# Transformer block: attention, gated recurrence, product-key routing and expert layer

A Trainium2 kernel in raw Bass, and a series of changes to it. Each change is traced through the code, then its result is given.

The kernel runs its stages one after another: projections, banded attention, a gated recurrence, an output projection, product-key routing, a gate table and an expert layer. Within a stage each engine runs its own instruction stream, and semaphores carry every order between engines. In `recur` every engine except the sync engine loops over the 8 heads: Pool builds `gaps`, the Scalar engine exponentiates them into `decays`, the Vector engine forms `halves`, and the Tensor engine multiplies them into `g_bank`, over `LEVELS = 7` levels with two buffers each. The transposed `k_out` and the values give the chunk states, and `o_bank` collects each head's output before it is copied to `mix`. The semaphores count up over all heads, so a wait such as `LEVELS * h + l + 1` names one level of one head.

## The inputs

The reference program's inputs, by name, type and shape:

~~~text
x: float32 [1, 512, 2048]
meta_tokens: float32 [16, 2048]
hgrn_lb_logits: float32 [2, 1024]
ln_mix_g: float32 [1, 2048]
w_in: float32 [1, 2048, 5632]
q_norm_g: float32 [1, 128]
k_norm_g: float32 [1, 128]
attn_sinks: float32 [1, 8]
hgrn_norm_g: float32 [1, 1024]
w_out: float32 [1, 2048, 2048]
ln_ffn_g: float32 [1, 2048]
peer_w_q: float32 [1, 2048, 2048]
peer_sub_keys: float32 [1, 8, 2, 128, 128]
peer_u: float32 [1, 16384, 2048]
peer_v: float32 [1, 16384, 2048]
~~~

## The kernel

This version passes the check below. Parts that the changes do not touch are left out, as marked.

~~~python
from contextlib import ExitStack
import numpy as np
import concourse.bass as bass
from concourse import mybir
ALU = mybir.AluOpType
ACT = mybir.ActivationFunctionType
AX = mybir.AxisListType
F32 = mybir.dt.float32
F32R = mybir.dt.float32r
U32 = mybir.dt.uint32
U8 = mybir.dt.uint8
P = 128
D = 2048
DC = D // P
T = 512
TB = T // P
M = 16
L = M + T
HD = 128
QH, KVH = 8, 2
GROUP = QH // KVH
RH = 8
ROPE = 32
HALF = ROPE // 2
EPS = 1e-6
SCALE = HD ** -0.5
BAND = 2 * P
KEYS = M + BAND
NEG = -1e30
LEVELS = 7
PH, NK, TOPK = 8, 128, 16
PC = 512
KB = 1024
BASE = 16512
class Count:
    def __init__(self, eng, sem):
        self.eng, self.sem, self.n, self.reg, self.per = eng, sem, 0, None, 0
    def up(self, ins):
        ins.then_inc(self.sem, 1)
        self.n += 1
    def link(self, ins):
        self.up(ins)
        self.wait()
    def wait(self):
        self.eng.wait_ge(self.sem, self.n if self.reg is None else self.reg * self.per + self.n)
    def enter(self, reg, per):
        self.reg, self.per, self.start = reg, per, self.n
    def leave(self, trips):
        assert self.n - self.start == self.per, (self.n - self.start, self.per)
        self.n = self.start + trips * self.per
        self.reg = None
class Place:
    def __init__(self, nc):
        self.nc = nc
    def __call__(self, name, shape, dtype, kb):
        off = BASE + int(round(kb * KB))
        assert off % 4 == 0
        return self.nc.alloc_sbuf_tensor_at(name, shape, dtype, offset=off)
def inverse_root(dve, link, out, square, root, spare):
    link(dve.reciprocal(out, root))
    link(dve.tensor_tensor(spare, out, out, ALU.mult))
    link(dve.tensor_tensor(spare, spare, square, ALU.mult))
    link(dve.tensor_scalar(spare, spare, -0.5, 1.5, ALU.mult, ALU.add))
    link(dve.tensor_tensor(out, out, spare, ALU.mult))
def norm_rows(nc, tag, tiles, gain, parts, ident, place, kb, first_loads=None, more_loads=None,
# ... lines 66 to 68 left out
    with ExitStack() as ctx:
        def sem(name):
            return ctx.enter_context(nc.semaphore(f"{tag}_{name}"))
# ... lines 72 to 79 left out
        banks = [ctx.enter_context(nc.psum_tensor(f"{tag}_bank{b}", [P, 4, P], F32)) for b in range(4)]
# ... lines 81 to 83 left out
        def _(sp):
            if first_loads:
                first_loads(sp)
            for i, (rows, m, col, src) in enumerate(tiles):
                if src is not None:
                    sp.dma_start(rows, src).then_inc(loaded[i], 16)
            if more_loads:
                more_loads(sp)
# ... lines 92 to 109 left out
        @block.gpsimd
        def _(pool):
            for i, (rows, m, col, src) in enumerate(tiles):
                for g in range(groups):
                    k = i * groups + g
                    pool.wait_ge(high, k + 1)
                    pool.tensor_tensor(lo[:, 4 * g:4 * g + 4, col:col + m], whole[:, k % 4, :, 0:m],
                                       hi[:, 4 * g:4 * g + 4, col:col + m].bitcast(F32),
                                       ALU.subtract).then_inc(low, 1)
# ... lines 119 to 166 left out
SPAN = 2
STEPS = DC // SPAN
RAW = 4
class Stream:
    def __init__(self, nc, tag, place, kb, src):
        self.src = src
        self.raw = place(f"{tag}_raw", [P, RAW, SPAN, PC], F32, kb)
        self.hi = place(f"{tag}_hi", [P, 2, SPAN, PC], F32R, kb + 16)
        self.lo = place(f"{tag}_lo", [P, 2, SPAN, PC], F32R, kb + 24)
        self.loaded = [nc.alloc_semaphore(f"{tag}_loaded{i}") for i in range(RAW)]
        self.high, self.low, self.used = (nc.alloc_semaphore(f"{tag}_{name}")
                                          for name in ("high", "low", "used"))
    def load(self, sp, p, g, ahead=False):
        if not ahead:
            sp.wait_ge(self.low, p * STEPS + (g - RAW + 1))
        sp.dma_start(self.raw[:, g % RAW], self.src[p, :, g * SPAN:(g + 1) * SPAN, :])\
            .then_inc(self.loaded[g % RAW], 16)
    def load_start(self, sp):
        for g in range(RAW):
            self.load(sp, 0, g, ahead=True)
    def load_rest(self, sp, pieces):
        for g in range(RAW, STEPS):
            self.load(sp, 0, g)
        with sp.Fori(1, pieces) as p:
            for g in range(STEPS):
                self.load(sp, p, g)
    def split_high(self, act, p, g):
        act.wait_ge(self.loaded[g % RAW], p * (16 * STEPS // RAW) + 16 * (g // RAW + 1))
        act.wait_ge(self.used, p * STEPS + (g + 1))
        act.copy(self.hi[:, g % 2], self.raw[:, g % RAW]).then_inc(self.high, 1)
    def split_low(self, eng, p, g):
        eng.wait_ge(self.high, p * STEPS + (g + 1))
        eng.tensor_tensor(self.lo[:, g % 2], self.raw[:, g % RAW], self.hi[:, g % 2].bitcast(F32),
                          ALU.subtract).then_inc(self.low, 1)
    def split_low_all(self, eng, pieces):
        with eng.Fori(0, pieces) as p:
            for g in range(STEPS):
                self.split_low(eng, p, g)
    def start_free(self, pe):
        pe.sem_inc(self.used, 2)
    def await_step(self, pe, p, g):
        pe.wait_ge(self.low, p * STEPS + (g + 1))
    def release(self, ins):
        ins.then_inc(self.used, 1)
    def await_piece(self, eng, p):
        eng.wait_ge(self.used, p * STEPS + (STEPS + 2))
    def parts(self, g, c):
        return self.hi[:, g % 2, c], self.lo[:, g % 2, c]
def product(pe, out, left, right, first, last):
    pe.matmul(out, left[0], right[0], start=first, stop=False)
    pe.matmul(out, left[1], right[0], start=False, stop=False)
    return pe.matmul(out, left[0], right[1], start=False, stop=last)
META_PIECES, PLAIN_PIECES, TURNED_PIECES = 3, 4, 4
NAT_PIECES = META_PIECES + PLAIN_PIECES
PIECES = NAT_PIECES + TURNED_PIECES
ORDER = [2, 7, 8, 0, 1, 9, 10, 3, 4, 5, 6]
KV_PIECE, HI_PIECE, Q_PIECE, HG_PIECE = 0, 1, 3, 5
def project(nc, stream, hn, nat, nat_meta, turned):
    with ExitStack() as ctx:
        def sem(name):
            return ctx.enter_context(nc.semaphore(f"proj_{name}"))
        unit_done = sem("unit_done")
        even_free, odd_free, meta_free = sem("even_free"), sem("odd_free"), sem("meta_free")
        banks = [ctx.enter_context(nc.psum_tensor(f"proj_bank{b}", [P, PC], F32)) for b in range(4)]
        meta_bank = [ctx.enter_context(nc.psum_tensor(f"proj_meta{b}", [P, PC], F32))
                     for b in range(4)]
        block = ctx.enter_context(nc.Block())
        def halves(tokens, c):
            return [part[:, c, tokens] for part in hn]
        def tile(tb):
            return slice(M + tb * P, M + (tb + 1) * P)
        @block.sync
        def _(sp):
            stream.load_rest(sp, PIECES)
        @block.gpsimd
        def _(pool):
            stream.split_low_all(pool, PIECES)
        @block.tensor
        def _(pe):
            stream.start_free(pe)
            def bank_wait(p, b):
                pe.wait_ge((even_free, odd_free)[b % 2], p * 2 + (b // 2 + 1))
# ... lines 249 to 302 left out
        def _(act):
            act.sem_inc(odd_free, 2)
            act.sem_inc(meta_free, 1)
            def await_bank(p, b):
                if b == 1:
                    act.wait_ge(unit_done, p * 3 + 2)
                else:
                    stream.await_piece(act, p)
            def empty_natural(p, with_meta):
                for tb in (1, 3):
                    await_bank(p, tb)
                    act.copy(nat[:, p, tb, :], banks[tb][:, :]).then_inc(odd_free, 1)
                if with_meta:
                    act.copy(nat_meta[:, p, :], meta_bank[0][0:M, :]).then_inc(meta_free, 1)
            def empty_turned(p):
                for cb in (1, 3):
                    await_bank(p, cb)
                    act.copy(turned[:, p * 4 + (cb - 4 * NAT_PIECES), M:L], banks[cb][:, :])\
                        .then_inc(odd_free, 1)
                for cb in range(4):
                    last = act.copy(turned[:, p * 4 + (cb - 4 * NAT_PIECES), 0:M],
                                    meta_bank[cb][:, 0:M])
                last.then_inc(meta_free, 1)
            def run(first, end, empty):
                with act.Fori(first, end) as p:
                    for g in range(1, STEPS):
                        stream.split_high(act, p, g)
                    stream.split_high(act, p + 1, 0)
                    empty(p)
# ... lines 332 to 337 left out
            empty_turned(PIECES - 1)
def pl(start, count):
    return bass.ds(start, count)
def attend(nc, place, kb, nat, nat_meta, mix, cst):
    units = GROUP * TB
    qk = GROUP + 1
    with ExitStack() as ctx:
        def sem(name):
            return ctx.enter_context(nc.semaphore(f"att_{name}"))
        def bank(name, shape):
            return ctx.enter_context(nc.psum_tensor(f"att_{name}", shape, F32))
# ... lines 349 to 373 left out
        def heads(u):
            return u // TB, u % TB
        @block.scalar
        def _(act):
            with act.Fori(0, KVH) as g:
# ... lines 379 to 388 left out
                for k in range(qk):
                    act.wait_ge(turned, g * qk + k + 1)
                    if k == 0:
                        act.wait_ge(out_done, g * units)
                    if k < GROUP:
                        act.copy(qT[:, k, :], prep_bank[k % 2][:, :, :].rearrange("p t d -> p (t d)"))\
# ... lines 395 to 398 left out
                for s in range(units + 1):
# ... lines 400 to 410 left out
                    if s:
                        u = s - 1
                        act.wait_ge(probs_turned, g * units + u + 1)
                        if u >= 2:
                            act.wait_ge(out_done, g * units + u - 1)
                        act.copy(probsT_meta[:, u % 2, :], t_bank[u % 2][0:M, 2, :])
                        lo = 0 if u % TB else 1
# ... lines 418 to 420 left out
        def _(dve):
# ... lines 422 to 426 left out
            with dve.Fori(0, KVH) as g:
# ... lines 428 to 461 left out
                dve.wait_ge(turned, g * qk + qk)
                dve.wait_ge(out_done, g * units)
                dve.tensor_copy(kT[:, 0:M], t_bank[0][:, 0, 0:M]).then_inc(key_out, 1)
                for s in range(units + 2):
# ... lines 466 to 486 left out
                    if s >= 2:
                        u = s - 2
                        h, n = heads(u)
                        dve.wait_ge(out_done, g * units + u + 1)
                        dve.tensor_scalar(mix[:, n, pl(g * (GROUP * HD) + h * HD, HD)],
                                          o_bank[u % 2][:, :], inv[:, u:u + 1], None, ALU.mult)\
# ... lines 493 to 495 left out
        def _(pe):
            ident = cst["ident"]
            with pe.Fori(0, KVH) as g:
# ... lines 499 to 511 left out
                for s in range(units + 2):
# ... lines 513 to 539 left out
                    if s >= 2:
# ... lines 541 to 551 left out
                        pe.matmul(o_bank[b][:, :], probsT_meta[:, b, :],
                                  nat_meta[:, KV_PIECE, value], start=False, stop=True)\
                            .then_inc(out_done, 1)
PREP_LINKS = 2 + 5 + 1 + 3 + 2 * 3
def rotate(dve, link, x1, x2, a, b, cos, sin):
    dve.tensor_tensor(a, x1, sin, ALU.mult)
    link(dve.tensor_tensor(b, x2, sin, ALU.mult))
    dve.tensor_tensor(x1, x1, cos, ALU.mult)
    link(dve.tensor_tensor(x2, x2, cos, ALU.mult))
    dve.tensor_tensor(x1, x1, b, ALU.subtract)
    link(dve.tensor_tensor(x2, x2, a, ALU.add))
def recur(nc, place, kb, nat, nat_meta, turned, mix, cst, stream):
    grams = LEVELS + 1
    with ExitStack() as ctx:
        def sem(name):
            return ctx.enter_context(nc.semaphore(f"rec_{name}"))
        def bank(name, shape):
            return ctx.enter_context(nc.psum_tensor(f"rec_{name}", shape, F32))
        keys = place("rec_keys", [P, RH, L], F32, kb)
        logs = place("rec_logs", [P, RH, L], F32, kb + 16.5)
        gaps = place("rec_gaps", [P, 2, T], F32, kb + 33)
        decays = place("rec_decays", [P, 2, T], F32, kb + 37)
        halves = place("rec_halves", [P, 2, T], F32, kb + 41)
        scores = place("rec_scores", [P, TB, P], F32, kb + 45)
        q_in = place("rec_q_in", [P, T], F32, kb + 47)
        k_out = place("rec_k_out", [P, L], F32, kb + 49)
        gap_out = place("rec_gap_out", [P, L], F32, kb + 51.5)
        k_now = place("rec_k_now", [P, T], F32, kb + 54)
        grown = place("rec_grown", [P, T], F32, kb + 56)
        k_outT = place("rec_k_outT", [P, TB, HD], F32, kb + 58)
        state = place("rec_state", [P, TB, HD], F32, kb + 60)
        lb = place("rec_lb", [P, 2, RH], F32, kb + 62)
        diff = place("rec_diff", [P, RH], F32, kb + 62.25)
        stat = place("rec_stat", [P, 4, TB * RH], F32, kb + 62.5)
        query, gate = turned[:, 0:RH, :], turned[:, RH:2 * RH, :]
        apart, bounded = sem("apart"), sem("bounded")
        opened, logged, bounds, summed = sem("opened"), sem("logged"), sem("bounds"), sem("summed")
        gap_ready, decay_ready, half_ready = sem("gap_ready"), sem("decay_ready"), sem("half_ready")
        gram_done, gram_out, copied = sem("gram_done"), sem("gram_out"), sem("k_now_copied")
        out_gap, edge_ready = sem("out_gap"), sem("edge_ready")
        in_out_ready, k_turned, k_turned_out = sem("in_out"), sem("k_turned"), sem("k_turned_out")
        update_done, state_ready = sem("update_done"), sem("state_ready")
        out_done, out_copied, mix_ready = sem("out_done"), sem("out_copied"), sem("mix_ready")
        squared, meaned, rooted, silu = sem("squared"), sem("meaned"), sem("rooted"), sem("silu")
        waited = sem("waited")
        g_bank = [bank(f"g{b}", [P, TB, P]) for b in range(2)]
        k_bank, u_bank = bank("k", [P, TB, P]), bank("u", [P, TB, HD])
        o_bank = bank("o", [P, TB, HD])
        block = ctx.enter_context(nc.Block())
        def value(h, c):
            return nat[:, h // 4 + HI_PIECE, c, pl((h % 4) * HD, HD)]
        def split(ap, l):
            return ap.rearrange("p (n s m) -> p n s m", s=2, m=P >> (l + 1))
        @block.sync
        def _(sp):
            sp.wait_ge(squared, 1)
            stream.load_start(sp)
        @block.gpsimd
        def _(pool):
            pool.wait_ge(logged, 1)
            pool.wait_ge(summed, 1)
            with pool.Fori(0, RH) as h:
                b_real = logs[:, h, M:L]
                def gap(l):
                    m = P >> (l + 1)
                    b, d = split(b_real, l), split(gaps[:, l % 2, :], l)
                    edge = b[:, :, 0, m - 1:m].to_broadcast([P, T // (2 * m), m])
                    if l >= 2:
                        pool.wait_ge(decay_ready, LEVELS * h + l - 1)
                    elif l == 0:
                        pool.wait_ge(decay_ready, LEVELS * h)
                    pool.tensor_tensor(d[:, :, 0, :], edge, b[:, :, 0, :], ALU.subtract)
                    pool.tensor_tensor(d[:, :, 1, :], b[:, :, 1, :], edge, ALU.subtract)\
                        .then_inc(gap_ready, 1)
                gap(0)
                gap(1)
                pool.wait_ge(gram_done, grams * h)
                pool.tensor_copy(k_now[:, :], keys[:, h, M:L]).then_inc(copied, 1)
                for l in range(2, LEVELS):
                    gap(l)
        @block.scalar
        def _(act):
            act.wait_ge(apart, 1)
            act.activation(lb[:, 0, :], diff[:, :], ACT.Sigmoid)
            act.activation(lb[:, 1, :], diff[:, :], ACT.Sigmoid, scale=-1.0).then_inc(bounded, 1)
            act.activation(logs[:, :, :], query, ACT.Sigmoid).then_inc(opened, 1)
            act.activation(keys[:, :, :], gate, ACT.Sigmoid, scale=-1.0).then_inc(opened, 1)
            act.wait_ge(opened, 2)
            act.activation(gate, gate, ACT.Sigmoid).then_inc(opened, 1)
            act.wait_ge(bounds, 1)
            act.activation(gate, gate, ACT.Ln).then_inc(logged, 1)
            act.wait_ge(summed, 1)
            with act.Fori(0, RH) as h:
                act.wait_ge(in_out_ready, 2 * h)
                act.activation(grown[:, :], logs[:, h, M:L], ACT.Exp).then_inc(edge_ready, 1)
                act.wait_ge(out_gap, h + 1)
                act.wait_ge(edge_ready, 2 * h + 1)
                act.wait_ge(k_turned, h)
                act.activation(k_out[:, :], gap_out[:, :], ACT.Exp).then_inc(edge_ready, 1)
                for l in range(LEVELS):
                    b = l % 2
                    act.wait_ge(gap_ready, LEVELS * h + l + 1)
                    if l >= 2:
                        act.wait_ge(half_ready, LEVELS * h + l - 1)
                    act.activation(decays[:, b, :], gaps[:, b, :], ACT.Exp)\
                        .then_inc(decay_ready, 1)
                    if l == 1:
                        act.wait_ge(k_turned, h + 1)
                        act.copy(k_outT[:, 0:TB - 1, :], k_bank[:, 0:TB - 1, :])
                        act.copy(k_outT[0:M, TB - 1, :], k_bank[0:M, TB - 1, :])\
                            .then_inc(k_turned_out, 1)
                act.wait_ge(out_done, h + 1)
                act.copy(mix[:, :, pl(h * HD + QH * HD, HD)], o_bank[:, :, :]).then_inc(out_copied, 1)
            act.wait_ge(out_copied, RH)
            act.activation(logs_as_squares(logs), mix[:, :, QH * HD:], ACT.Square).then_inc(squared, 1)
            act.activation(keys_as_gates(keys), hg_view(nat), ACT.Sigmoid).then_inc(silu, 1)
            act.wait_ge(meaned, 1)
            act.activation(stat[:, 2, :], stat[:, 1, :], ACT.Sqrt).then_inc(rooted, 1)
        @block.tensor
        def _(pe):
            ident = cst["ident"]
            with pe.Fori(0, RH) as h:
                pe.wait_ge(copied, h + 1)
                pe.wait_ge(gram_out, grams * h)
                for c in range(TB):
                    last = pe.matmul(g_bank[0][:, c, :], k_now[:, c * P:(c + 1) * P],
                                     query[:, h, pl(M + c * P, P)], start=True, stop=True)
                last.then_inc(gram_done, 1)
                pe.wait_ge(in_out_ready, 2 * h + 2)
                for c in range(TB - 1):
                    pe.transpose(k_bank[:, c, :], k_out[:, M + c * P:M + (c + 1) * P], ident[:, :])
                pe.transpose(k_bank[0:M, TB - 1, :], k_out[:, 0:M], ident[:, :])\
                    .then_inc(k_turned, 1)
                for l in range(LEVELS):
                    b = (l + 1) % 2
                    pe.wait_ge(half_ready, LEVELS * h + l + 1)
                    if l:
                        pe.wait_ge(gram_out, grams * h + l)
                    tile = halves[:, l % 2, :]
                    for c in range(TB):
                        part = tile[:, c * P:(c + 1) * P]
                        last = pe.matmul(g_bank[b][:, c, :], part, part, start=True, stop=True)
                    last.then_inc(gram_done, 1)
                    if l == 2:
                        pe.wait_ge(k_turned_out, h + 1)
                        for c in range(TB - 1):
                            pe.matmul(u_bank[:, c, :], k_outT[:, c, :], value(h, c),
                                      start=True, stop=True)
                        pe.matmul(u_bank[:, TB - 1, :], k_outT[0:M, TB - 1, :],
                                  nat_meta[:, h // 4 + HI_PIECE, pl((h % 4) * HD, HD)],
                                  start=True, stop=True).then_inc(update_done, 1)
                pe.wait_ge(gram_out, grams * (h + 1))
                pe.wait_ge(state_ready, TB * (h + 1))
                pe.wait_ge(out_copied, h)
                for c in range(TB):
                    pe.matmul(o_bank[:, c, :], scores[:, c, :], value(h, c), start=True, stop=False)
                    last = pe.matmul(o_bank[:, c, :], q_in[:, c * P:(c + 1) * P], state[:, c, :],
                                     start=False, stop=True)
                last.then_inc(out_done, 1)
        @block.vector
        def _(dve):
# ... lines 713 to 717 left out
            dve.wait_ge(opened, 3)
            for h in range(RH):
                dve.tensor_scalar(keys[:, h, :], keys[:, h, :], lb[:, 1, h:h + 1], None, ALU.mult)
                last = dve.tensor_scalar(gate[:, h, :], gate[:, h, :], lb[:, 1, h:h + 1],
                                         lb[:, 0, h:h + 1], ALU.mult, ALU.add)
            last.then_inc(bounds, 1)
            dve.wait_ge(logged, 1)
            for h in range(RH):
                last = dve.tensor_tensor_scan(logs[:, h, :], cst["keep"][:, :], gate[:, h, :], 0.0,
                                              ALU.mult, ALU.add)
            last.then_inc(summed, 1)
            dve.wait_ge(summed, 1)
            with dve.Fori(0, RH) as h:
# ... lines 731 to 736 left out
                dve.tensor_tensor(gap_out[:, 0:M], logs[:, h, M - 1:M].to_broadcast([P, M]),
                                  logs[:, h, 0:M], ALU.subtract).then_inc(out_gap, 1)
                def half(l):
                    w, e = split(halves[:, l % 2, :], l), split(decays[:, l % 2, :], l)
                    dve.wait_ge(decay_ready, LEVELS * h + l + 1)
                    if l >= 2:
                        dve.wait_ge(gram_done, grams * h + l)
                    dve.tensor_tensor(w[:, :, 0, :], e[:, :, 0, :],
                                      split(keys[:, h, M:L], l)[:, :, 0, :], ALU.mult)
                    dve.tensor_tensor(w[:, :, 1, :], e[:, :, 1, :],
                                      split(query[:, h, M:L], l)[:, :, 1, :], ALU.mult)\
                        .then_inc(half_ready, 1)
                def pick(l):
                    dve.wait_ge(gram_done, grams * h + l + 2)
                    dve.wait_ge(gram_out, grams * h + l + 1)
                    dve.sem_inc(waited, 1)
                    dve.copy_predicated(
                        scores[:, :, :],
                        cst["level_mask"][:, l, :].unsqueeze(1).to_broadcast([P, TB, P]),
                        g_bank[(l + 1) % 2][:, :, :]).then_inc(gram_out, 1)
                dve.wait_ge(edge_ready, 2 * h + 1)
                dve.wait_ge(out_done, h)
                dve.tensor_tensor(q_in[:, :], grown[:, :], query[:, h, M:L], ALU.mult)\
                    .then_inc(in_out_ready, 1)
                dve.wait_ge(edge_ready, 2 * h + 2)
                dve.tensor_tensor(k_out[:, :], k_out[:, :], keys[:, h, :], ALU.mult)\
                    .then_inc(in_out_ready, 1)
                dve.wait_ge(gram_done, grams * h + 1)
                dve.tensor_tensor(scores[:, :, :], g_bank[0][:, :, :],
                                  cst["ident"][:, :].unsqueeze(1).to_broadcast([P, TB, P]),
                                  ALU.mult).then_inc(gram_out, 1)
                for l in range(LEVELS):
                    half(l)
                    if l:
                        pick(l - 1)
                    if l == 4:
                        dve.wait_ge(update_done, h + 1)
                        dve.tensor_copy(state[:, 0, :], u_bank[:, TB - 1, :])\
                            .then_inc(state_ready, 1)
                        for c in range(TB - 1):
                            dve.wait_ge(state_ready, TB * h + c + 1)
                            dve.scalar_tensor_tensor(state[:, c + 1, :], state[:, c, :],
                                                     grown[:, (c + 1) * P - 1:(c + 1) * P],
                                                     u_bank[:, c, :], ALU.mult, ALU.add)\
                                .then_inc(state_ready, 1)
                pick(LEVELS - 1)
            outs = mix[:, :, QH * HD:].rearrange("p t (h d) -> p t h d", d=HD)
            gates = hg_view(nat)
            squares = logs_as_squares(logs)
# ... lines 786 to 795 left out
            dve.tensor_tensor(gates, gates, keys_as_gates(keys), ALU.mult)
            tail.link(dve.tensor_tensor(outs, outs, stat[:, 3, :].rearrange("p (t h) -> p t h", h=RH)
                                        .unsqueeze(3).to_broadcast([P, TB, RH, HD]), ALU.mult))
            rows = mix[:, :, QH * HD:]
            tail.link(dve.tensor_tensor(rows, rows, cst["hgrn_gain"][:, :].unsqueeze(1)
                                        .to_broadcast([P, TB, RH * HD]), ALU.mult))
            dve.tensor_tensor(rows.rearrange("p t (j c) -> p j t c", c=PC),
                              rows.rearrange("p t (j c) -> p j t c", c=PC), gates, ALU.mult)
def logs_as_squares(logs):
    return logs[:, :, :].rearrange("p h t -> p (h t)")[:, 0:TB * RH * HD]\
        .rearrange("p (t c) -> p t c", t=TB)
def hg_view(nat):
    return nat[:, HG_PIECE:HG_PIECE + 2, :, :]
def keys_as_gates(keys):
    return keys[:, :, :].rearrange("p h t -> p (h t)")[:, 0:TB * RH * HD]\
        .rearrange("p (j t c) -> p j t c", j=2, t=TB)
OUT_PIECES = D // PC
def mix_out(nc, stream, mix, mixT, h, x, cst):
    hi, lo = mixT
    with ExitStack() as ctx:
        def sem(name):
            return ctx.enter_context(nc.semaphore(f"out_{name}"))
        turned, high, low = sem("turned"), sem("high"), sem("low")
        x_loaded, unit_done, added = sem("x_loaded"), sem("unit_done"), sem("added")
        t_bank = [ctx.enter_context(nc.psum_tensor(f"out_t{b}", [P, TB, P], F32)) for b in range(4)]
        banks = [ctx.enter_context(nc.psum_tensor(f"out_bank{b}", [P, PC], F32)) for b in range(4)]
        block = ctx.enter_context(nc.Block())
        @block.sync
        def _(sp):
            sp.wait_ge(turned, DC)
            sp.dma_start(h[:, :, :], x.rearrange("(b p) d -> p b d", p=P)).then_inc(x_loaded, 16)
            stream.load_rest(sp, OUT_PIECES)
        @block.gpsimd
        def _(pool):
            stream.split_low_all(pool, OUT_PIECES)
        @block.tensor
# ... lines 832 to 884 left out
HC = 2 * PH
def route(nc, place, kb, stream, xT, picks, cst):
    with ExitStack() as ctx:
        def sem(name):
            return ctx.enter_context(nc.semaphore(f"route_{name}"))
# ... lines 890 to 904 left out
        chain, scores_used, shifted, exp_done = (sem("chain"), sem("scores_used"), sem("shifted"),
                                                 sem("exp_done"))
        waited = sem("waited")
        q_bank = [ctx.enter_context(nc.psum_tensor(f"route_q{k}", [P, T], F32)) for k in range(4)]
        s_bank = [ctx.enter_context(nc.psum_tensor(f"route_s{k}", [P, TB, NK], F32)) for k in range(4)]
# ... lines 910 to 912 left out
        def _(sp):
            stream.load_rest(sp, pieces)
        @block.gpsimd
        def _(pool):
            stream.split_low_all(pool, pieces)
        @block.tensor
        def _(pe):
            stream.start_free(pe)
            def queries(p, steps, peeled=False):
                for g in steps:
                    stream.await_step(pe, p, g)
# ... lines 924 to 954 left out
        def _(act):
            def empty_queries(p):
                for k in range(4):
                    if k < 3:
                        act.wait_ge(q_done, p * 3 + (k + 1))
                    else:
                        stream.await_piece(act, p)
                    act.copy(qT[:, k, :], q_bank[k][:, :]).then_inc(q_out, 1)
            def empty_scores(p, used=True):
                for k in range(4):
                    act.wait_ge(s_done, p * 4 + (k - 3))
                    if used and k % 2 == 0:
                        act.wait_ge(scores_used, p * 2 + (k // 2 - 3))
                    act.copy(sc[:, k], s_bank[k][:, :, :]).then_inc(s_out, 1)
            stream.split_high(act, 0, 0)
            for g in range(1, STEPS):
# ... lines 971 to 986 left out
        def _(dve):
            count = Count(dve, chain)
            link = count.link
            def take_wait():
                dve.sem_inc(waited, 1)
            def top16(rows, rests, values, places):
                take_wait()
                for part in range(2):
# ... lines 995 to 1007 left out
                    take_wait()
            def head(i, j):
                k, at = 2 * j, i * (2 * TOPK) + j * TOPK
                dve.wait_ge(s_out, i * 4 + (2 * j + 2))
                both = [(c, tb) for c in range(2) for tb in range(TB)]
                top16([sc[:, k + c, tb, :] for c, tb in both], [rest[:, c, tb, :] for c, tb in both],
                      [val[:, c, tb, :] for c, tb in both], [idx[:, c, tb, :] for c, tb in both])
                dve.sem_inc(scores_used, 1)
                dve.tensor_copy(idx_f[:, :, :, :], idx[:, :, :, :])
                link(dve.tensor_tensor(
                    cand[:, :, :].rearrange("p b (i j) -> p b i j", j=TOPK),
                    val[:, 0].unsqueeze(3).to_broadcast([P, TB, TOPK, TOPK]),
                    val[:, 1].unsqueeze(2).to_broadcast([P, TB, TOPK, TOPK]), ALU.add))
                tiles = range(TB)
                top16([cand[:, b, :] for b in tiles], [cand_rest[:, b, :] for b in tiles],
                      [best[:, b, :] for b in tiles], [pos[:, 0, b, :] for b in tiles])
                dve.tensor_copy(picks[2][:, :, pl(at, TOPK)], best[:, :, :])
                dve.tensor_scalar(pos[:, 1], pos[:, 0], 4, None, ALU.logical_shift_right)
                link(dve.tensor_scalar(pos[:, 2], pos[:, 0], TOPK - 1, None, ALU.bitwise_and))
                link(dve.tensor_copy(pos_f[:, :, :, :], pos[:, 1:3]))
                for c in range(2):
                    last = dve.tensor_tensor(
                        hot[:, c].rearrange("p b n r -> p (b n) r"),
                        pos_f[:, c].rearrange("p b n -> p (b n)").unsqueeze(2)
                        .to_broadcast([P, TB * TOPK, TOPK]),
                        cst["iota"][:, 0:TOPK].unsqueeze(1).to_broadcast([P, TB * TOPK, TOPK]),
                        ALU.is_equal)
                link(last)
                for c in range(2):
                    last = dve.tensor_tensor(
                        hot[:, c], hot[:, c],
                        idx_f[:, c].unsqueeze(2).to_broadcast([P, TB, TOPK, TOPK]), ALU.mult)
                link(last)
                for c in range(2):
                    last = dve.tensor_reduce(picks[c][:, :, pl(at, TOPK)], hot[:, c], AX.X, ALU.add)
                link(last)
            with dve.Fori(0, pieces) as i:
                count.enter(i, 2 * (4 + 1 + 4 + 2 + 3))
                head(i, 0)
                head(i, 1)
                count.leave(pieces)
            gates = picks[2][:, :, :].rearrange("p b (h n) -> p b h n", n=TOPK)
# ... lines 1050 to 1057 left out
                              .to_broadcast([P, TB, PH, TOPK]), ALU.mult)
SLOTS, SLOT_TOKENS = 4, 4
TABLE_TOKENS = 64
PARTS = T // TABLE_TOKENS
def gate_table(nc, stages, hot, picks, picksT, table, cst, at_turned):
    run = SLOTS * SLOT_TOKENS
    slots_of_part = TABLE_TOKENS // SLOT_TOKENS
    with ExitStack() as ctx:
        def sem(name):
            return ctx.enter_context(nc.semaphore(f"table_{name}"))
        turned, turned_out = sem("turned"), sem("turned_out")
        hot_ready, gated = sem("hot_ready"), sem("gated")
        banks_done, banks_out = sem("banks_done"), sem("banks_out")
        stored = [sem("stored0"), sem("stored1")]
        t_bank = [ctx.enter_context(nc.psum_tensor(f"table_t{b}", [P, TB, P], F32)) for b in range(3)]
        banks = [ctx.enter_context(nc.psum_tensor(f"table_b{b}", [P, SLOT_TOKENS, NK], F32))
                 for b in range(SLOTS)]
        block = ctx.enter_context(nc.Block())
        def gates(t):
            return picksT[:, 2, pl(t, SLOT_TOKENS)].unsqueeze(2).to_broadcast([P, SLOT_TOKENS, NK])
        @block.sync
        def _(sp):
            sp.wait_ge(turned, 3)
            at_turned(sp)
            with sp.Fori(0, PARTS // 2) as q:
                for s in range(2):
                    sp.wait_ge(banks_out, q * (2 * slots_of_part) + (slots_of_part * (s + 1) + SLOTS))
                    sp.dma_start(table[q * 2 + s], stages[s][:]).then_inc(stored[s], 16)
            for s in stored:
                sp.wait_ge(s, 16 * PARTS // 2)
        @block.tensor
        def _(pe):
            pe.sem_inc(banks_done, SLOTS)
            for k in range(3):
                for tb in range(TB):
                    last = pe.transpose(t_bank[k][:, tb, :], picks[k][:, tb, :], cst["ident"][:, :])
                last.then_inc(turned, 1)
            with pe.Fori(0, T // run) as i:
                for s in range(SLOTS):
                    pe.wait_ge(gated, i * SLOTS + (s + 1))
                    pe.wait_ge(banks_out, i * SLOTS + (s + 1))
                    for j in range(SLOT_TOKENS):
                        last = pe.matmul(banks[s][:, j, :], hot[:, s, 1, j, :], hot[:, s, 0, j, :],
                                         start=True, stop=True)
                    last.then_inc(banks_done, 1)
        @block.gpsimd
        def _(pool):
            pool.wait_ge(turned_out, 3)
            with pool.Fori(0, T // run) as i:
                for s in range(SLOTS):
                    pool.wait_ge(hot_ready, i * SLOTS + (s + 1))
                    pool.tensor_tensor(hot[:, s, 1], hot[:, s, 1], gates(i * run + s * SLOT_TOKENS),
                                       ALU.mult).then_inc(gated, 1)
        @block.vector
        def _(dve):
            for k in range(3):
                dve.wait_ge(turned, k + 1)
                dve.tensor_copy(picksT[:, k, :], t_bank[k][:, :, :].rearrange("p b t -> p (b t)"))\
                    .then_inc(turned_out, 1)
            dve.wait_ge(turned_out, 3)
            with dve.Fori(0, T // run) as i:
                for s in range(SLOTS):
                    dve.wait_ge(banks_done, i * SLOTS + (s + 1))
                    dve.tensor_tensor(hot[:, s],
                                      cst["iota"][:, :].unsqueeze(1).unsqueeze(1)
                                      .to_broadcast([P, 2, SLOT_TOKENS, NK]),
                                      picksT[:, 0:2, pl(i * run + s * SLOT_TOKENS, SLOT_TOKENS)]
                                      .unsqueeze(3).to_broadcast([P, 2, SLOT_TOKENS, NK]),
                                      ALU.is_equal).then_inc(hot_ready, 1)
        @block.scalar
        def _(act):
            act.sem_inc(banks_out, SLOTS)
            for q in range(PARTS):
                if q >= 2:
                    act.wait_ge(stored[q % 2], 16 * (q // 2))
                with act.Fori(0, TABLE_TOKENS // run) as i:
                    for s in range(SLOTS):
                        act.wait_ge(banks_done, i * SLOTS + (slots_of_part * q + s + SLOTS + 1))
                        act.copy(stages[q % 2][:, :, pl(i * run + s * SLOT_TOKENS, SLOT_TOKENS)],
                                 banks[s][:, :, :].rearrange("p t i -> p i t"))\
                            .then_inc(banks_out, 1)
GROUPS = NK // 2
HALF_D = D // 2
def experts(nc, place, h, xT, u, v, raw, loaded, load_raw, table, out):
    xh, xl = xT
    with ExitStack() as ctx:
        def sem(name):
            return ctx.enter_context(nc.semaphore(f"exp_{name}"))
# ... lines 1146 to 1158 left out
        a_bank = [ctx.enter_context(nc.psum_tensor(f"exp_a{b}", [P, T], F32)) for b in range(2)]
        o_bank = [ctx.enter_context(nc.psum_tensor(f"exp_o{b}", [P, PC], F32)) for b in range(D // PC)]
        block = ctx.enter_context(nc.Block())
        units = TB * (D // PC)
        def wait(eng, s, value):
            if not isinstance(value, int) or value > 0:
                eng.wait_ge(s, value)
# ... lines 1166 to 1188 left out
            def v_phase(g, parity, k):
                for n in range(4):
                    wait(sp, low, 4 * (k - 1) + (n + 1))
                    load_raw(sp, v, g, n)
# ... lines 1193 to 1230 left out
        def _(act):
            def split_high(kind, g, k, n):
                if n == 0:
                    wait(act, a_done if kind == "u" else o_done, g * (2 if kind == "u" else units))
                act.wait_ge(loaded[n], 16 * (k + 1))
                act.copy(part(uh if kind == "u" else vh, kind, n), raw[:, n, :]).then_inc(high, 1)
            def phase(kind, g, parity, k, after):
                late = after is None or kind == after[0]
# ... lines 1239 to 1254 left out
        def _(dve):
            dve.sem_inc(o_out, 4)
            def split_low(kind, g, k, n):
                dve.wait_ge(high, 4 * k + (n + 1))
                dve.tensor_tensor(part(ul if kind == "u" else vl, kind, n), raw[:, n, :],
                                  part(uh if kind == "u" else vh, kind, n).bitcast(F32), ALU.subtract)\
                    .then_inc(low, 1)
            def phase(kind, g, parity, k, after):
# ... lines 1263 to 1279 left out
                else:
                    for n in range(units):
                        tb, dc = n // 4, n % 4
                        dve.wait_ge(o_done, g * units + (n + 1))
                        sums = h[:, tb, dc * PC:(dc + 1) * PC]
                        dve.tensor_tensor(sums, sums, o_bank[dc][:, :], ALU.add).then_inc(o_out, 1)
                        if n % 4 == 2 and not late:
                            split_low(*after, k + 1, n // 4)
# ... lines 1288 to 1293 left out
def part(tile, kind, n):
    b, half = n // 2, n % 2
    if kind == "u":
        return tile[:, b, half * (DC // 2):(half + 1) * (DC // 2), :].rearrange("p c e -> p (c e)")
    return tile[:, b, half * HALF_D:(half + 1) * HALF_D]
# ... lines 1299 to 1322 left out
def build(nc, a, out):
# ... lines 1324 to 1343 left out
    raw_in = [nc.alloc_semaphore(f"exp_raw_in{n}") for n in range(4)]
    sub_keys = place("sub_keys", [P, HC, NK], F32, 128)
    table = nc.dram_tensor("gate_table", [PARTS, NK, NK, TABLE_TOKENS], F32, kind="Internal").ap()
# ... lines 1347 to 1357 left out
    early_in, late_in = nc.alloc_semaphore("early_consts"), nc.alloc_semaphore("late_consts")
    keys_loaded = nc.alloc_semaphore("sub_keys_loaded")
    def load_early(sp):
        for dst, src in early:
            sp.dma_start(dst[:], src).then_inc(early_in, 16)
    def load_late(sp):
        w_in.load_start(sp)
        for dst, src in late:
            sp.dma_start(dst[:], src).then_inc(late_in, 16)
    def narrow_mask(dve):
        dve.wait_ge(late_in, 16 * len(late))
        dve.tensor_copy(cst["level_mask"][:], mask_wide[:])
    def load_keys(sp):
        w_q.load_start(sp)
        sp.dma_start(sub_keys[:], a["sub_keys"]).then_inc(keys_loaded, 16)
        sp.wait_ge(keys_loaded, 16)
# ... lines 1374 to 1383 left out
    def load_raw(sp, weights, g, n):
        sp.dma_start(raw[:, n, :], weights[g * 2 + n // 2, :, (n % 2) * HALF_D:(n % 2 + 1) * HALF_D])\
            .then_inc(raw_in[n], 16)
    def load_first_experts(sp):
        for n in range(4):
            load_raw(sp, a["u"], 0, n)
    gate_table(nc, stages, hot, picks, picksT, table, cst, load_first_experts)
    experts(nc, place, h, xT, a["u"], a["v"], raw, raw_in, load_raw, table, out)
CONSTANTS = [
# ... lines 1393 to 1399 left out
ROWS = ("iota", "qk_gain", "sinks", "keep", "hgrn_gain")
def turn_rows(w, pieces, cols):
    return w.reshape(DC, P, pieces, cols).transpose(2, 1, 0, 3)
def kernel(**inputs):
# ... lines 1404 to 1429 left out
    aps = {name[3:]: nc.dram_tensor(name, value.shape, mybir.dt.from_np(value.dtype),
                                    kind="ExternalInput").ap() for name, value in arrays.items()}
    out = nc.dram_tensor("out_dram", [T, D], F32, kind="ExternalOutput").ap()
# ... lines 1433 to 1436 left out
~~~

## The check

Each version is built for the chip and then run in the instruction-level simulator with its race detector on. The run must end, and the outputs must be finite and agree with the reference within bounds. A version can fail by a data race (a PSUM bank conflict among them), a semaphore race, a deadlock, NaN or inf, wrong values, a read of memory that it has not written, or a refusal by the build. The simulator fills memory that was never written with NaN and refuses most reads of bytes that still belong to an earlier tile.

## Change 1, to the kernel above

~~~diff
--- before.py
+++ after.py
@@ -677,11 +677,6 @@
                     last = pe.matmul(g_bank[0][:, c, :], k_now[:, c * P:(c + 1) * P],
                                      query[:, h, pl(M + c * P, P)], start=True, stop=True)
                 last.then_inc(gram_done, 1)
-                pe.wait_ge(in_out_ready, 2 * h + 2)
-                for c in range(TB - 1):
-                    pe.transpose(k_bank[:, c, :], k_out[:, M + c * P:M + (c + 1) * P], ident[:, :])
-                pe.transpose(k_bank[0:M, TB - 1, :], k_out[:, 0:M], ident[:, :])\
-                    .then_inc(k_turned, 1)
                 for l in range(LEVELS):
                     b = (l + 1) % 2
                     pe.wait_ge(half_ready, LEVELS * h + l + 1)
@@ -692,6 +687,12 @@
                         part = tile[:, c * P:(c + 1) * P]
                         last = pe.matmul(g_bank[b][:, c, :], part, part, start=True, stop=True)
                     last.then_inc(gram_done, 1)
+                    if l == 0:
+                        pe.wait_ge(in_out_ready, 2 * h + 2)
+                        for c in range(TB - 1):
+                            pe.transpose(k_bank[:, c, :], k_out[:, M + c * P:M + (c + 1) * P], ident[:, :])
+                        pe.transpose(k_bank[0:M, TB - 1, :], k_out[:, 0:M], ident[:, :])\
+                            .then_inc(k_turned, 1)
                     if l == 2:
                         pe.wait_ge(k_turned_out, h + 1)
                         for c in range(TB - 1):
~~~

The change moves the Tensor engine's wait on `in_out_ready` and its transposes of `k_out` into `k_bank` from before the level loop to after the level 0 Gram products. Two things are to be checked: whether the waits on `half_ready`, `k_turned` and `k_turned_out` form no cycle in the new order, and whether `k_out` and `k_bank` stay unchanged until their readers of the same head finish.

In head `h` the Scalar engine raises `decay_ready` to `7h + 1` and `7h + 2` before it meets `act.wait_ge(k_turned, h + 1)` at `l == 1`. The Vector engine raises `in_out_ready` to `2h + 2` and `gram_out` to `8h + 1`, and then runs `half(0)`, which needs only `decay_ready` at `7h + 1`. So `half_ready` reaches `7h + 1` without `k_turned` at `h + 1`. The level 0 Gram runs, the transposes find `in_out_ready` at `2h + 2`, and `k_turned` reaches `h + 1`. The Scalar engine then copies `k_bank` and raises `k_turned_out`, which the Tensor engine asks for only at `l == 2`. No wait points back.

`k_out` is next rewritten by the Exp of head `h + 1`, which waits for `k_turned` at `h + 1`. That increment sits on the last transpose, and the Trainium skill ("TensorE: Matmul & The Clock Gate") states that matmuls complete in program order, so it covers all four. `k_bank` is next written in head `h + 1`, behind `pe.wait_ge(k_turned_out, h + 1)` of head `h`, which follows both copies into `k_outT`.

Verdict: it passes the check.

Result: the version passed the check.

## Change 2, on top of change 1

~~~diff
--- before.py
+++ after.py
@@ -593,7 +593,7 @@
         update_done, state_ready = sem("update_done"), sem("state_ready")
         out_done, out_copied, mix_ready = sem("out_done"), sem("out_copied"), sem("mix_ready")
         squared, meaned, rooted, silu = sem("squared"), sem("meaned"), sem("rooted"), sem("silu")
-        waited = sem("waited")
+        waited, pool_waited = sem("waited"), sem("pool_waited")
         g_bank = [bank(f"g{b}", [P, TB, P]) for b in range(2)]
         k_bank, u_bank = bank("k", [P, TB, P]), bank("u", [P, TB, HD])
         o_bank = bank("o", [P, TB, HD])
@@ -620,6 +620,8 @@
                         pool.wait_ge(decay_ready, LEVELS * h + l - 1)
                     elif l == 0:
                         pool.wait_ge(decay_ready, LEVELS * h)
+                    if l != 1:
+                        pool.sem_inc(pool_waited, 1)
                     pool.tensor_tensor(d[:, :, 0, :], edge, b[:, :, 0, :], ALU.subtract)
                     pool.tensor_tensor(d[:, :, 1, :], b[:, :, 1, :], edge, ALU.subtract)\
                         .then_inc(gap_ready, 1)
@@ -641,12 +643,18 @@
             act.wait_ge(bounds, 1)
             act.activation(gate, gate, ACT.Ln).then_inc(logged, 1)
             act.wait_ge(summed, 1)
-            with act.Fori(0, RH) as h:
-                act.wait_ge(in_out_ready, 2 * h)
+            def copy_out(h):
+                act.wait_ge(out_done, h)
+                act.copy(mix[:, :, pl(h * HD + (QH - 1) * HD, HD)], o_bank[:, :, :])\
+                    .then_inc(out_copied, 1)
+            def head(h, first):
+                if not first:
+                    act.wait_ge(state_ready, TB * h)
                 act.activation(grown[:, :], logs[:, h, M:L], ACT.Exp).then_inc(edge_ready, 1)
                 act.wait_ge(out_gap, h + 1)
                 act.wait_ge(edge_ready, 2 * h + 1)
-                act.wait_ge(k_turned, h)
+                if not first:
+                    act.wait_ge(k_turned, h)
                 act.activation(k_out[:, :], gap_out[:, :], ACT.Exp).then_inc(edge_ready, 1)
                 for l in range(LEVELS):
                     b = l % 2
@@ -660,8 +668,10 @@
                         act.copy(k_outT[:, 0:TB - 1, :], k_bank[:, 0:TB - 1, :])
                         act.copy(k_outT[0:M, TB - 1, :], k_bank[0:M, TB - 1, :])\
                             .then_inc(k_turned_out, 1)
-                act.wait_ge(out_done, h + 1)
-                act.copy(mix[:, :, pl(h * HD + QH * HD, HD)], o_bank[:, :, :]).then_inc(out_copied, 1)
+            head(0, True)
+            with act.Fori(1, RH) as h:
+                head(h, False)
+            copy_out(RH)
             act.wait_ge(out_copied, RH)
             act.activation(logs_as_squares(logs), mix[:, :, QH * HD:], ACT.Square).then_inc(squared, 1)
             act.activation(keys_as_gates(keys), hg_view(nat), ACT.Sigmoid).then_inc(silu, 1)
@@ -755,6 +765,7 @@
                         scores[:, :, :],
                         cst["level_mask"][:, l, :].unsqueeze(1).to_broadcast([P, TB, P]),
                         g_bank[(l + 1) % 2][:, :, :]).then_inc(gram_out, 1)
+                half(0)
                 dve.wait_ge(edge_ready, 2 * h + 1)
                 dve.wait_ge(out_done, h)
                 dve.tensor_tensor(q_in[:, :], grown[:, :], query[:, h, M:L], ALU.mult)\
@@ -767,8 +778,8 @@
                                   cst["ident"][:, :].unsqueeze(1).to_broadcast([P, TB, P]),
                                   ALU.mult).then_inc(gram_out, 1)
                 for l in range(LEVELS):
-                    half(l)
                     if l:
+                        half(l)
                         pick(l - 1)
                     if l == 4:
                         dve.wait_ge(update_done, h + 1)
@@ -1068,7 +1079,7 @@
             return ctx.enter_context(nc.semaphore(f"table_{name}"))
         turned, turned_out = sem("turned"), sem("turned_out")
         hot_ready, gated = sem("hot_ready"), sem("gated")
-        banks_done, banks_out = sem("banks_done"), sem("banks_out")
+        banks_done, banks_out, waited = sem("banks_done"), sem("banks_out"), sem("waited")
         stored = [sem("stored0"), sem("stored1")]
         t_bank = [ctx.enter_context(nc.psum_tensor(f"table_t{b}", [P, TB, P], F32)) for b in range(3)]
         banks = [ctx.enter_context(nc.psum_tensor(f"table_b{b}", [P, SLOT_TOKENS, NK], F32))
@@ -1107,6 +1118,7 @@
             with pool.Fori(0, T // run) as i:
                 for s in range(SLOTS):
                     pool.wait_ge(hot_ready, i * SLOTS + (s + 1))
+                    pool.sem_inc(waited, 1)
                     pool.tensor_tensor(hot[:, s, 1], hot[:, s, 1], gates(i * run + s * SLOT_TOKENS),
                                        ALU.mult).then_inc(gated, 1)
         @block.vector
~~~

The change restructures the Scalar engine's per-head loop into `head` and `copy_out`, issues `half(0)` earlier, and adds semaphore increments after Pool waits. Two things are to be checked: whether `out_copied` reaches each value that the Tensor and Scalar engines wait for, with every head's `o_bank` copied to `mix`, and whether `grown` and `decays` are rewritten only after the previous head's reads.

`out_copied` is raised only inside `copy_out`, and the only call is `copy_out(RH)`, placed after `with act.Fori(1, RH) as h:`. The Tensor engine executes `pe.wait_ge(out_copied, h)` before each head's `o_bank` products. Head 0 needs 0 and passes; head 1 needs 1, and the count is 0.

To reach `copy_out(RH)` the Scalar engine must finish trip `h = 2`, which contains `act.wait_ge(k_turned, h + 1)`, a wait for 3. `k_turned` rises once per head, so its third increment belongs to the transposes of head 2. Those stand behind the Tensor engine's wait for `out_copied` at 1 in head 1. The Tensor engine waits for the copy, and the copy waits for the Tensor engine: the circle is closed. Behind it lies a second fault: one copy could never satisfy `act.wait_ge(out_copied, RH)`, which asks for 8.

The second place holds. `state_ready` at `TB * h` follows the last read of `grown`, and `out_gap` at `h + 1` follows `pick(LEVELS - 1)` of the head before, hence its last reads of `decays`.

Verdict: it deadlocks.

Result: the version deadlocked.

~~~text
DeadlockException: Deadlock detected!
simulate(): machine quiescent with 31 timeline(s) still parked — deadlock:
  Core 0: PE waits for ACT, ACT waits for PE.
  The program has branches, so an instruction said to be still to come may never run.
  Core 0: PE is stuck at I-3592 (Matmult, kernel.py:718): rec_out_copied (Sem182) is 0 and must be >= 1. ACT I-3417 (TensorCopy, kernel.py:648) would add 1, but comes 19 instructions after I-3387, where ACT is stu
~~~

## Change 3, to the kernel above

~~~diff
--- before.py
+++ after.py
@@ -593,7 +593,7 @@
         update_done, state_ready = sem("update_done"), sem("state_ready")
         out_done, out_copied, mix_ready = sem("out_done"), sem("out_copied"), sem("mix_ready")
         squared, meaned, rooted, silu = sem("squared"), sem("meaned"), sem("rooted"), sem("silu")
-        waited = sem("waited")
+        waited, pool_waited = sem("waited"), sem("pool_waited")
         g_bank = [bank(f"g{b}", [P, TB, P]) for b in range(2)]
         k_bank, u_bank = bank("k", [P, TB, P]), bank("u", [P, TB, HD])
         o_bank = bank("o", [P, TB, HD])
@@ -620,6 +620,8 @@
                         pool.wait_ge(decay_ready, LEVELS * h + l - 1)
                     elif l == 0:
                         pool.wait_ge(decay_ready, LEVELS * h)
+                    if l != 1:
+                        pool.sem_inc(pool_waited, 1)
                     pool.tensor_tensor(d[:, :, 0, :], edge, b[:, :, 0, :], ALU.subtract)
                     pool.tensor_tensor(d[:, :, 1, :], b[:, :, 1, :], edge, ALU.subtract)\
                         .then_inc(gap_ready, 1)
@@ -641,12 +643,18 @@
             act.wait_ge(bounds, 1)
             act.activation(gate, gate, ACT.Ln).then_inc(logged, 1)
             act.wait_ge(summed, 1)
-            with act.Fori(0, RH) as h:
-                act.wait_ge(in_out_ready, 2 * h)
+            def copy_out(h):
+                act.wait_ge(out_done, h)
+                act.copy(mix[:, :, pl(h * HD + (QH - 1) * HD, HD)], o_bank[:, :, :])\
+                    .then_inc(out_copied, 1)
+            def head(h, first):
+                if not first:
+                    act.wait_ge(state_ready, TB * h)
                 act.activation(grown[:, :], logs[:, h, M:L], ACT.Exp).then_inc(edge_ready, 1)
                 act.wait_ge(out_gap, h + 1)
                 act.wait_ge(edge_ready, 2 * h + 1)
-                act.wait_ge(k_turned, h)
+                if not first:
+                    act.wait_ge(k_turned, h)
                 act.activation(k_out[:, :], gap_out[:, :], ACT.Exp).then_inc(edge_ready, 1)
                 for l in range(LEVELS):
                     b = l % 2
@@ -656,12 +664,16 @@
                     act.activation(decays[:, b, :], gaps[:, b, :], ACT.Exp)\
                         .then_inc(decay_ready, 1)
                     if l == 1:
+                        if not first:
+                            copy_out(h)
                         act.wait_ge(k_turned, h + 1)
                         act.copy(k_outT[:, 0:TB - 1, :], k_bank[:, 0:TB - 1, :])
                         act.copy(k_outT[0:M, TB - 1, :], k_bank[0:M, TB - 1, :])\
                             .then_inc(k_turned_out, 1)
-                act.wait_ge(out_done, h + 1)
-                act.copy(mix[:, :, pl(h * HD + QH * HD, HD)], o_bank[:, :, :]).then_inc(out_copied, 1)
+            head(0, True)
+            with act.Fori(1, RH) as h:
+                head(h, False)
+            copy_out(RH)
             act.wait_ge(out_copied, RH)
             act.activation(logs_as_squares(logs), mix[:, :, QH * HD:], ACT.Square).then_inc(squared, 1)
             act.activation(keys_as_gates(keys), hg_view(nat), ACT.Sigmoid).then_inc(silu, 1)
@@ -754,6 +766,7 @@
                         scores[:, :, :],
                         cst["level_mask"][:, l, :].unsqueeze(1).to_broadcast([P, TB, P]),
                         g_bank[(l + 1) % 2][:, :, :]).then_inc(gram_out, 1)
+                half(0)
                 dve.wait_ge(edge_ready, 2 * h + 1)
                 dve.wait_ge(out_done, h)
                 dve.tensor_tensor(q_in[:, :], grown[:, :], query[:, h, M:L], ALU.mult)\
@@ -766,8 +779,8 @@
                                   cst["ident"][:, :].unsqueeze(1).to_broadcast([P, TB, P]),
                                   ALU.mult).then_inc(gram_out, 1)
                 for l in range(LEVELS):
-                    half(l)
                     if l:
+                        half(l)
                         pick(l - 1)
                     if l == 4:
                         dve.wait_ge(update_done, h + 1)
@@ -1067,7 +1080,7 @@
             return ctx.enter_context(nc.semaphore(f"table_{name}"))
         turned, turned_out = sem("turned"), sem("turned_out")
         hot_ready, gated = sem("hot_ready"), sem("gated")
-        banks_done, banks_out = sem("banks_done"), sem("banks_out")
+        banks_done, banks_out, waited = sem("banks_done"), sem("banks_out"), sem("waited")
         stored = [sem("stored0"), sem("stored1")]
         t_bank = [ctx.enter_context(nc.psum_tensor(f"table_t{b}", [P, TB, P], F32)) for b in range(3)]
         banks = [ctx.enter_context(nc.psum_tensor(f"table_b{b}", [P, SLOT_TOKENS, NK], F32))
@@ -1106,6 +1119,7 @@
             with pool.Fori(0, T // run) as i:
                 for s in range(SLOTS):
                     pool.wait_ge(hot_ready, i * SLOTS + (s + 1))
+                    pool.sem_inc(waited, 1)
                     pool.tensor_tensor(hot[:, s, 1], hot[:, s, 1], gates(i * run + s * SLOT_TOKENS),
                                        ALU.mult).then_inc(gated, 1)
         @block.vector
~~~

The change peels the first head from the Scalar engine's loop, moves each `o_bank` copy into the next head, issues `half(0)` earlier, and adds increments after Pool waits. Two things are to be checked: whether `grown` and `decays` are rewritten only after the previous head's last reads, and whether each `copy_out` reads its own head's `o_bank` and writes that head's columns of `mix`.

`grown` is read by the `q_in` product and by three `scalar_tensor_tensor` updates of `state`. `head` waits for `state_ready` at `TB * h`; the fourth increment of head `h - 1` sits on the last of those updates. The `q_in` product comes before it through `in_out_ready`, the transposes, `k_turned_out` and `update_done`. `decays` is first rewritten after `act.wait_ge(out_gap, h + 1)`. The Vector engine raises that count after `pick(LEVELS - 1)` of head `h - 1`, which waited for `gram_done` at `8h`; the level 6 Gram behind it waited for `half_ready` at `7h`, so all seven `half` calls had read.

`copy_out(h)` waits for `out_done` at `h`, the products of head `h - 1`. Its columns start at `h * HD + 7 * HD`, which is `(h - 1) * HD + QH * HD`, the columns of head `h - 1`. The Tensor engine overwrites `o_bank` in head `h` only after `out_copied` reaches `h`. Before this copy the Scalar engine has already issued levels 0 and 1, so the early `half(0)` gets `decay_ready` at `7h + 1`, and `out_done` at `h` needs only counts of head `h - 1`, so the wait ends. `copy_out(RH)` brings `out_copied` to 8.

Verdict: it passes the check.

Result: the version passed the check.

## Change 4, on top of change 3

~~~diff
--- before.py
+++ after.py
@@ -689,11 +689,6 @@
                     last = pe.matmul(g_bank[0][:, c, :], k_now[:, c * P:(c + 1) * P],
                                      query[:, h, pl(M + c * P, P)], start=True, stop=True)
                 last.then_inc(gram_done, 1)
-                pe.wait_ge(in_out_ready, 2 * h + 2)
-                for c in range(TB - 1):
-                    pe.transpose(k_bank[:, c, :], k_out[:, M + c * P:M + (c + 1) * P], ident[:, :])
-                pe.transpose(k_bank[0:M, TB - 1, :], k_out[:, 0:M], ident[:, :])\
-                    .then_inc(k_turned, 1)
                 for l in range(LEVELS):
                     b = (l + 1) % 2
                     pe.wait_ge(half_ready, LEVELS * h + l + 1)
@@ -704,6 +699,12 @@
                         part = tile[:, c * P:(c + 1) * P]
                         last = pe.matmul(g_bank[b][:, c, :], part, part, start=True, stop=True)
                     last.then_inc(gram_done, 1)
+                    if l == 0:
+                        pe.wait_ge(in_out_ready, 2 * h + 2)
+                        for c in range(TB - 1):
+                            pe.transpose(k_bank[:, c, :], k_out[:, M + c * P:M + (c + 1) * P], ident[:, :])
+                        pe.transpose(k_bank[0:M, TB - 1, :], k_out[:, 0:M], ident[:, :])\
+                            .then_inc(k_turned, 1)
                     if l == 2:
                         pe.wait_ge(k_turned_out, h + 1)
                         for c in range(TB - 1):
~~~

The change moves the Tensor engine's `k_out` transposes, with their wait on `in_out_ready`, from ahead of the level loop to just after the level 0 Gram products. Two things are to be checked: whether `k_turned` can still rise while the Scalar engine sits in `copy_out` or its `k_turned` wait, and whether `k_bank` is rewritten only after the previous head's copy into `k_outT`.

When the Scalar engine enters `copy_out(h)` it has raised `edge_ready` to `2h + 2` and `decay_ready` to `7h + 2`. `out_done` at `h` needs `gram_out` at `8h`, `state_ready` at `4h` and `out_copied` at `h - 1`, all fed by head `h - 1`, so the copy runs. Then it waits for `k_turned` at `h + 1`. The Tensor engine needs `copied` at `h + 1`, and `half_ready` at `7h + 1` from the early `half(0)`, which needs only `decay_ready` at `7h + 1`. It also needs `in_out_ready` at `2h + 2`, for which the Vector engine waits on `edge_ready` and on `out_done` at `h`. All of these are raised without `k_turned` at `h + 1`, so the transposes run and the count rises.

`k_bank` is written by these transposes alone and read by the two copies into `k_outT`, the second of which raises `k_turned_out`. In head `h - 1` the Tensor engine passes `pe.wait_ge(k_turned_out, h + 1)` at `l == 2`, there a wait for `h`. The transposes of head `h` come later in its stream, so both copies have finished reading.

Verdict: it passes the check.

Result: the version passed the check.

## Change 5, to the kernel above

~~~diff
--- before.py
+++ after.py
@@ -766,8 +766,8 @@
                                   cst["ident"][:, :].unsqueeze(1).to_broadcast([P, TB, P]),
                                   ALU.mult).then_inc(gram_out, 1)
                 for l in range(LEVELS):
-                    half(l)
                     if l:
+                        half(l)
                         pick(l - 1)
                     if l == 4:
                         dve.wait_ge(update_done, h + 1)
~~~

The change moves the call `half(l)` in the Vector engine's level loop under `if l:`, beside `pick(l - 1)`. Two things are to be checked: whether `half_ready` reaches every count of the form `LEVELS * h + l + 1` that the Tensor engine waits for, and whether `halves[:, 0, :]` holds the level 0 products of the current head when the level 0 Gram reads it.

`half(l)` is the only code that raises `half_ready`, one increment per call. The level loop now calls it for `l` from 1 to 6, so a head adds 6 where the Tensor engine's waits in head 0 run from 1 to 7. The first increment, the one that level 0 waits for, comes from `half(1)`. The wait for 7 at level 6 could not be met, because `pick(LEVELS - 1)` would need `gram_done` at 8 first; that is a second fault, but six earlier levels stand before it.

`half(1)` waits for `decay_ready` at 2, which the Scalar engine raises, and writes `halves[:, 1, :]`. `half_ready` becomes 1, and the Tensor engine passes `pe.wait_ge(half_ready, LEVELS * h + l + 1)` at `h = 0`, `l = 0`. Its tile is `halves[:, l % 2, :]`, so `halves[:, 0, :]`. Only `half` with an even level writes that buffer, and the first such call is `half(2)`, which waits for `gram_done` at 2, the count that this very Gram raises. The level 0 matmul therefore reads a half of `rec_halves` that the recurrence has never written, and the check fails a read of memory that the version has not written.

Verdict: it reads memory that it has not written, or goes out of bounds.

Result: the version read memory that it had not written, or went out of bounds.

~~~text
RuntimeError: Attempt to read data for sbuf tensor rec_halves_3156 (id: 75) accessed memory that's potentially conflicting with
  - att_rot_1949 (line 58, 
~~~
